# A change to a kernel

A Trainium2 kernel in Tile. Each change is traced through the code before it is run; then its result is given, and at the end why.

## The inputs

From the reference program:

~~~python
D_MODEL = 1024
BATCH = 1
SEQ = 256
DEPTH = 2
SSM_WIDTH = 512
SSM_GROUP = 16
SSM_GROUPS = SSM_WIDTH // SSM_GROUP
SSM_STATE = 64
LOG_DT_MIN = math.log(1e-3)
LOG_DT_MAX = math.log(1e-1)
ATTN_HEADS = 8
HEAD_DIM = 64
ATTN_WIDTH = ATTN_HEADS * HEAD_DIM
Q_BLOCK = 128
D_FF = 2816
FFN_RES = 0.5
N_SUB = 3
RMS_EPS = 1e-6
IN_WIDTH = SSM_WIDTH + 3 * ATTN_WIDTH + ATTN_HEADS + 2 * D_MODEL
kernel_name = "hybrid_s5_fox_macaron_adaln"
_drawn_inputs = setup_inputs
def setup_inputs(seed: int = 0) -> dict:
    key = jax.random.key(seed)
    ks = jax.random.split(key, 24)
    f32 = jnp.float32
    nrm = lambda k, shape, s: jax.random.normal(k, shape, f32) * s
    D, G, P, N = D_MODEL, SSM_GROUPS, SSM_STATE, SSM_GROUP
    a_im_init = jnp.pi * jnp.arange(P, dtype=f32)
    return {
        "x": nrm(ks[0], (BATCH, SEQ, D), 1.0),
        "c": nrm(ks[1], (BATCH, D), 1.0),
        "mod_w": nrm(ks[2], (DEPTH, D, N_SUB * 3 * D), 0.5 * D ** -0.5),
        "mod_b": nrm(ks[3], (DEPTH, N_SUB * 3 * D), 0.01),
        "norm_pre": 1.0 + nrm(ks[4], (DEPTH, N_SUB, D), 0.02),
        "norm_post": 1.0 + nrm(ks[5], (DEPTH, N_SUB, D), 0.02),
        "ffn_w_in": nrm(ks[6], (DEPTH, 2, D, 2 * D_FF), D ** -0.5),
        "ffn_w_out": nrm(ks[7], (DEPTH, 2, D_FF, D), D_FF ** -0.5),
        "mix_w_in": nrm(ks[8], (DEPTH, D, IN_WIDTH), D ** -0.5),
        "forget_b": 3.0 + nrm(ks[9], (DEPTH, ATTN_HEADS), 0.5),
        "ssm_a_re": -0.5 + nrm(ks[10], (DEPTH, G, P), 0.01),
        "ssm_a_im": a_im_init + nrm(ks[11], (DEPTH, G, P), 0.01),
        "ssm_log_dt": jax.random.uniform(ks[12], (DEPTH, G), f32, LOG_DT_MIN, LOG_DT_MAX),
        "ssm_b_re": nrm(ks[13], (DEPTH, G, P, N), (2 * N) ** -0.5),
        "ssm_b_im": nrm(ks[14], (DEPTH, G, P, N), (2 * N) ** -0.5),
        "ssm_c_re": nrm(ks[15], (DEPTH, G, N, P), (2 * P) ** -0.5),
        "ssm_c_im": nrm(ks[16], (DEPTH, G, N, P), (2 * P) ** -0.5),
        "ssm_d": nrm(ks[17], (DEPTH, SSM_WIDTH), 1.0),
        "glu_w": nrm(ks[18], (DEPTH, SSM_WIDTH, 2 * D), SSM_WIDTH ** -0.5),
        "attn_w_out": nrm(ks[19], (DEPTH, ATTN_WIDTH, D), ATTN_WIDTH ** -0.5),
        "mix_w_out": nrm(ks[20], (DEPTH, D, D), D ** -0.5),
    }
def setup_inputs(seed=0):
    import zlib
    import numpy as np
    out = dict(_drawn_inputs(seed))
    spreads = {}
    factors = {'mod_b': 2.841,
     'norm_pre': 4.477,
     'norm_post': 5.63,
     'ssm_a_re': 64.0,
     'ssm_a_im': 27.776,
     'ssm_log_dt': 30.368,
     'ssm_b_re': 38.92,
     'ssm_b_im': 39.496,
     'ssm_c_re': 37.52,
     'ssm_c_im': 38.72}
    for name, (base, spread) in spreads.items():
        noise = np.random.default_rng([zlib.crc32(name.encode()), seed]).standard_normal(out[name].shape)
        drawn = base * np.exp(spread * noise) if base else spread * noise
        out[name] = __import__('jax').numpy.asarray(drawn.astype(out[name].dtype))
    for name, factor in factors.items():
        out[name] = (out[name] * factor).astype(out[name].dtype)
    return out
~~~

## The kernel

This version passes the check below. Parts that the changes do not touch are left out, as marked.

~~~python
import inspect
import numpy as np
import concourse.bacc as bacc
import concourse.bass as bass
import concourse.tile as tile
from concourse import bass_utils, mybir
F32 = mybir.dt.float32
F32R = mybir.dt.float32r
I32 = mybir.dt.int32
AF = mybir.ActivationFunctionType
ALU = mybir.AluOpType
AX = mybir.AxisListType
P = 128
D = 1024
SEQ = 256
NL = 2
FF = 2816
NU = FF // 256
TAIL = 4
H = 8
DH = 64
EPS = 1e-6
ROOT = 32.0
NEG = -1e30
MAGIC = 12582912.0
RAW = 11
SLOTS = 42
AHEAD = 6
HELD = 4
DEEP = 10
SPREAD = ((0, -4), (14, -10), (4, -12))
HOLD = 0.6
KEPT = {"ffn": 10, "mix0": 7, "mix1": 23, "mix2": 22, "mix3": 14, "mix4": 11}
TABLES = (11, 8)
TICKS = (1, 2)
FIRST = 1
TURN = 0.8
SLACK = 0.3
HASTE = 0.9
NEAR = 1
LATER = 4
SCAN, GELU, MERGE, TR = 0.5, 0.95, 0.5, 1.5
ENG = {mybir.EngineType.PE, mybir.EngineType.DVE, mybir.EngineType.Activation, mybir.EngineType.SP, mybir.EngineType.Pool}
CHUNK = {"u": 0, "q": 512, "k": 1024, "v": 1536, "ga0": 2056, "ga1": 2568, "gb0": 3080, "gb1": 3592}
def sub_weights(l, s, first=False):
    if s != 1:
        f = s // 2
        fi = lambda i: [("fi", l, f, i, j) for j in range(4)]
        fo = lambda i: [("fo", l, f, 2 * i), ("fo", l, f, 2 * i + 1)]
        if first:
            out = []
            for i in range(4, NU):
                out += fo(i - 4) + fi(i)
        else:
            out = fi(0) + fi(1)
            for i in range(2, NU):
                out += fi(i)
                if i - 2 < NU - TAIL:
                    out += fo(i - 2)
        for i in range(NU - TAIL, NU):
            out += fo(i)
        return out
    out = []
    for c in ("v", "ga0", "q", "k", "u", "ga1", "gb0", "gb1"):
        out += [("mi", l, c, j) for j in range(4)]
    out += [("ao", l, k) for k in range(4)]
    for n in range(2):
        out += [("gl", l, n, k) for k in range(4)]
    out += [("mo", l, k) for k in range(8)]
    return out
def vec(l, s, r):
    return [("mod", l, s, r, b) for b in range(8)]
def stream_order():
    order = []
    first = [("mod", 0, 0, r, k) for k in range(8) for r in (1, 0)]
    order += first[0:2] + [("fi", 0, 0, 0, 0)] + first[2:4]
    for n in range(1, 16):
        order += [("fi", 0, 0, n % 4, n // 4)] + first[3 + n:4 + n]
    mods = [
        vec(0, 0, 2) + vec(0, 1, 1) + vec(0, 1, 0),
        vec(0, 2, 1) + vec(0, 2, 0) + vec(0, 1, 2),
        vec(1, 0, 1) + vec(1, 0, 0) + vec(0, 2, 2) + vec(1, 1, 1),
        vec(1, 1, 0) + vec(1, 0, 2) + vec(1, 1, 2),
        [],
        vec(1, 2, 2),
    ]
    mods[2] += vec(1, 2, 1) + vec(1, 2, 0)
    for g in range(6):
        l, s = divmod(g, 3)
        w = sub_weights(l, s, g == 0)
        m = mods[g]
        lo, hi = SPREAD[0 if g == 0 else 1 + s % 2]
        hi += len(w)
        at = [lo + (hi - lo) * i // len(m) for i in range(len(m))]
        n = 0
        for i, key in enumerate(w):
            while n < len(m) and at[n] <= i:
                order.append(m[n])
                n += 1
            order.append(key)
        assert n == len(m)
    return order
class Timed:
    def __init__(self, plan, name, eng):
        self.plan, self.name, self.eng = plan, name, eng
    def __getattr__(self, op):
        f = getattr(self.eng, op)
        def call(*a, **k):
            r = f(*a, **k)
            outs = [k.get("out", a[0] if a else None), k.get("accum_out")]
            aps = [x for x in (*a, *k.values()) if isinstance(x, bass.AP)]
            self.plan.issue(self.name, op, [x for x in outs if isinstance(x, bass.AP)], aps, a)
            return r
        return call
class Task:
    def __init__(self, plan, gen, rank):
        self.plan, self.gen, self.rank, self.done = plan, gen, rank, False
        plan.tasks.append(self)
        self.at = 0.0
        plan.run(self)
    def request(self):
        return self.eng, self.at
    def run(self):
        self.eng = None
        try:
            self.eng, *deps = next(self.gen)
            if self.eng == "wait":
                self.on = deps[0]
            else:
                self.at = self.plan.ready(deps)
        except StopIteration:
            self.done, self.eng = True, None
            self.at = max(self.plan.clk[e] for e in ("dve", "act")) + self.plan.LATENCY
            self.plan.tasks.remove(self)
class Plan:
    LATENCY = 0.2
    DRAIN = 0.12
    SETS = {AF.Silu: 0, AF.Exp: 1, AF.Gelu_apprx_tanh: 2}
    def __init__(self):
        self.clk = dict.fromkeys(("pe", "dve", "act", "pool", "dma"), 0.0)
        self.times, self.tasks, self.untimed = {}, [], set()
        self.busy = False
        self.floor, self.set, self.last = None, 0, set()
    def ready(self, deps, eng=None):
        at = lambda t, e: 0.0 if e == eng else t
        return max((d if isinstance(d, float) else at(*self.times.get(d.tensor.name, (0.0, eng))) for d in deps),
                   default=0.0)
    def cost(self, eng, op, outs, aps):
        n = max(x.free_size() for x in (outs or aps))
        if eng == "pe":
            if op == "transpose":
                return 0.107
            r = aps[-1]
            c = r.free_size() / 2400
            return max(c, 0.107) if r.dtype == F32R else max(4 * c, 0.214)
        if eng == "dve":
            return 0.07 + n / 960
        if eng == "act":
            return (0.1 if len(aps) < 3 else 0.18) + n / 1200
        if eng == "pool":
            return 0.4 + n / 400
        return n * 4 * P / 360e3
    def issue(self, eng, op, outs, aps, args=()):
        t = max(self.clk[eng], self.ready([x for x in aps if x.tensor.name not in self.untimed], eng))
        if eng == "dma":
            t = max(t, self.clk["pe"] if self.floor is None else self.floor)
        if eng == "dve":
            if any(x.tensor.name in self.last for x in aps[len(outs):]):
                t += self.DRAIN
            self.last = {x.tensor.name for x in outs}
        t += self.cost(eng, op, outs, aps)
        if eng == "act":
            new = self.SETS.get(args[2], self.set)
            t += 1.28 * (new != self.set)
            self.set = new
        self.clk[eng] = t
        for x in outs:
            self.times[x.tensor.name] = t + (2.0 if eng == "dma" else self.LATENCY), eng
        if eng == "pe":
            self.pace()
    def run(self, task):
        busy, self.busy = self.busy, True
        task.run()
        self.busy = busy
    def pick(self, until):
        now = self.clk["pe"]
        best, soon = None, {}
        for t in sorted(self.tasks, key=lambda t: t.rank):
            eng, at = t.request()
            if eng == "wait" and t.on.done:
                return t
            if eng in (None, "pe", "wait"):
                continue
            at = max(at, self.clk[eng])
            if t.rank <= 0:
                soon[eng] = min(at, soon.get(eng, at))
            elif soon.get(eng, 1e9) < max(at, now) + HOLD:
                continue
            at = max(at, now)
            if at <= until and (best is None or at < best[0]):
                best = at, t
        return best and best[1]
    def pace(self):
        while not self.busy:
            t = self.pick(self.clk["pe"])
            if t is None:
                return
            self.run(t)
    def advance(self, cond):
        while not cond():
            t = self.pick(1e9)
            assert t is not None
            self.run(t)
    def finish(self, task):
        while not task.done:
            if task.eng == "pe":
                self.clk["pe"] = max(self.clk["pe"], task.at)
                self.run(task)
            elif task.eng == "wait":
                self.finish(task.on)
                self.run(task)
            else:
                self.advance(lambda: task.done or task.eng in ("pe", "wait"))
    def tick(self, most=9):
        for t in list(self.tasks):
            eng, at = t.request()
            if eng == "pe" and at <= self.clk["pe"] + 0.2 and most:
                self.run(t)
                most -= 1
class Part:
    def __init__(self, plan, request, run, rank):
        self.request, self.run, self.get_rank = request, run, rank
        plan.tasks.append(self)
    rank = property(lambda self: self.get_rank())
class Later:
    def __init__(self, plan, vector):
        self.plan, self.vector, self.ops = plan, vector, []
    def __getattr__(self, op):
        return lambda *a, **k: self.ops.append((getattr(self.vector, op), a, k))
    def run(self):
        end = 0.0
        while self.ops:
            if self.plan.clk["dve"] >= end:
                yield "dve",
                end = self.plan.clk["dve"] + TURN
            f, a, k = self.ops.pop(0)
            f(*a, **k)
            f = a = k = None
    def mix(self, a, b):
        na, nb = len(a), len(b)
        i = j = 0
        while i < na or j < nb:
            if j == nb or i < na and i * nb <= j * na:
                self.ops.append(a[i])
                i += 1
            else:
                self.ops.append(b[j])
                j += 1
    def take(self):
        ops, self.ops = self.ops, []
        return ops
class Stream:
    def __init__(self, kb, ws, order):
        self.kb, self.ws, self.order, self.plan = kb, ws, order, kb.plan
        self.dma = 0
        self.kept = KEPT["ffn"]
        self.hurry, self.over = None, []
        self.raw, self.mods, self.split = [], [], []
        self.live, self.fresh = {}, set()
        ahead = lambda: 0.4 if len(self.fresh) < NEAR else 1 if len(self.fresh) < AHEAD else 4
        Part(self.plan, self.hi_at, self.hi, ahead)
        Part(self.plan, self.lo_at, self.lo, ahead)
        Part(self.plan, self.mod_at, self.mod, self.mod_rank)
    def pump(self, most=None):
        kb, most = self.kb, most or RAW
        while self.dma < len(self.order) and len(self.raw) + len(self.mods) < most and self.used() < self.room():
            key = self.order[self.dma]
            t = kb.r4(f"raw{self.dma}")
            self.plan.floor = self.over[-DEEP] if len(self.over) >= DEEP else 0.0
            kb.nc.sync.dma_start(t, self.ws[self.dma])
            self.plan.floor = None
            (self.mods if key[0] == "mod" else self.raw).append((key, t))
            self.dma += 1
    def used(self):
        return len(self.raw) + len(self.mods) + 2 * (len(self.live) + len(self.split))
    def room(self):
        return SLOTS - self.kept - (TABLES[self.kb.stage] if self.kb.stage is not None else 0)
    def hi_at(self):
        if not self.raw or self.used() >= self.room() and len(self.fresh) + len(self.split) > 1:
            return None, 0.0
        return "act", self.plan.ready([self.raw[0][1]])
    def hi(self):
        key, t = self.raw.pop(0)
        hi = self.kb.r4("hi", F32R)
        self.kb.nc.scalar.activation(hi, t, AF.Copy)
        self.split.append((key, t, hi))
        self.pump()
    def lo_at(self):
        return ("dve", self.plan.ready([self.split[0][2]])) if self.split else (None, 0.0)
    def lo(self):
        key, t, hi = self.split.pop(0)
        lo = self.kb.r4("lo", F32R)
        self.kb.nc.vector.tensor_tensor(lo, t, hi, op=ALU.subtract)
        self.live[key] = hi, lo
        self.fresh.add(key)
        self.over.append(self.plan.clk["dve"])
    def mod_at(self):
        return ("dve", self.plan.ready([self.mods[0][1]])) if self.mods else (None, 0.0)
    def mod_rank(self):
        if self.mods and self.mods[0][0][1:3] == (0, 0) and self.mods[0][0][4] < FIRST:
            return 0
        return self.hurry if self.hurry is not None else 1 if len(self.mods) >= HELD else 3
    def mod(self):
        self.kb.mod_piece(*self.mods.pop(0))
        self.over.append(self.plan.clk["dve"])
        self.pump()
    def need(self, key):
        if key not in self.live:
            self.plan.advance(lambda: key in self.live)
        self.fresh.discard(key)
        return self.live[key]
    def done(self, key):
        del self.live[key]
        self.pump()
class Engines:
    def __init__(self, plan, nc):
        self.tensor = Timed(plan, "pe", nc.tensor)
        self.vector = Timed(plan, "dve", nc.vector)
        self.scalar = Timed(plan, "act", nc.scalar)
        self.gpsimd = Timed(plan, "pool", nc.gpsimd)
        self.sync = Timed(plan, "dma", nc.sync)
        self.raw = nc
class Kern:
    def __init__(self, tc, I, out, order):
        self.plan = Plan()
        self.tc, self.nc, self.I, self.out = tc, Engines(self.plan, tc.nc), I, out
        self.rows, self.vecs, self.xr, self.stage, self.bt = {}, {0, 1}, {}, None, None
        self.order = order
        self.n = 0
    def r4(self, name, dtype=F32, shape=(P, D)):
        self.n += 1
        return self.r4p.tile(list(shape), dtype, tag="r4", name=f"{name}_{self.n}")
    def sm(self, name, w=16):
        self.n += 1
        return self.smp.tile([P, 16], F32, tag="sm", name=f"{name}_{self.n}")[:, 0:w]
    def psum(self, name):
        self.n += 1
        return self.psp.tile([P, D], F32, tag="ps", name=f"{name}_{self.n}")
    def task(self, gen, rank=0):
        return Task(self.plan, gen, rank)
    def finish(self, task):
        self.plan.finish(task)
    def tick(self, most=9):
        self.plan.tick(most)
    def mm3(self, out, lh, ll, rh, rl, first, last):
        mm = self.nc.tensor.matmul
        mm(out, lh, rh, start=first, stop=False)
        mm(out, lh, rl, start=False, stop=False)
        mm(out, ll, rh, start=False, stop=last)
# ... lines 360 to 377 left out
    def mod_finish(self, l, s, r, bs):
        v = self.nc.vector
        i, n = 9 * l + 3 * s + r, 3 * l + s
        at = lambda t, k: t[:, 8 * k + bs.start:8 * k + bs.stop]
        col = at(self.mc, i)
        v.tensor_tensor(col, col, at(self.mb, i), op=ALU.add)
        if r == 1:
            v.scalar_tensor_tensor(col, col, 1.0, at(self.npre, n), op0=ALU.add, op1=ALU.mult)
        elif r == 2:
            v.scalar_tensor_tensor(col, col, 1.0 if s == 1 else 0.5, at(self.npost, n), op0=ALU.mult, op1=ALU.mult)
    def mod_rows(self, i):
        nc = self.nc
        n = 8 if i == 17 else 24
        yield "pe", self.plan.clk["dve"] + 0.2
        ps = self.psum("gT")
        nc.tensor.transpose(ps[0:n, 0:P], self.mc[:, 8 * i:8 * i + n], self.ident)
        t = self.r4("gT")
        nc.vector.tensor_copy(t[0:n, 0:P], ps[0:n, 0:P])
        nc.sync.dma_start(self.scr[("g", i)], t[0:n, 0:P])
# ... lines 397 to 409 left out
    def sumsq(self, src, junk, name):
        ss = self.sm(name)
        self.nc.scalar.activation(junk, src, AF.Square, accum_out=ss[:, 0:1])
        return ss
    def rstd(self, ss):
        g = self.nc.gpsimd
        g.tensor_scalar(ss[:, 1:2], ss[:, 0:1], D * EPS, None, op0=ALU.add)
        g.tensor_tensor(ss[:, 2:3], ss[:, 1:2], self.mhalf, op=ALU.pow)
        return ss[:, 2:3]
    def chain(self, m, y, rows, xn):
# ... lines 420 to 427 left out
        nc.vector.scalar_tensor_tensor(self.x[m], t, r, self.x[m], op0=ALU.mult, op1=ALU.add)
        if len(rows) == 1:
            nc.sync.dma_start(self.out[m], self.x[m])
            return
# ... lines 432 to 435 left out
    def x_need(self, m, k):
        if (m, k) not in self.xr:
            self.plan.advance(lambda: (m, k) in self.xr)
        return self.xr[m, k]
    def x_parts(self, m, k):
        for i in (0, 1) if m is None else (m,):
            t = self.x_need(i, k)
            self.plan.clk["pe"] = max(self.plan.clk["pe"], t)
        i = slice(0, 2) if m is None else m
        return self.xh[:, i, k, :], self.xl[:, i, k, :]
    def x_done(self, m, k):
        self.xr[m, k] = self.plan.clk["dve"] + self.plan.LATENCY
# ... lines 448 to 459 left out
        def split():
            for k in range(8):
                yield "dve", hi[k]
                sl = slice(k * P, k * P + P)
                nc.vector.scalar_tensor_tensor(self.xl[:, m, k, :], pt[:, sl], self.mc[:, c + k:c + k + 1],
                                               self.xh[:, m, k, :], op0=ALU.add, op1=ALU.subtract)
                self.x_done(m, k)
# ... lines 467 to 499 left out
    def ffn_in(self, units):
        l, f = self.l, self.s // 2
        pss = {i: self.psum(f"f{i}") for i in units}
        for j in range(4):
            for i in units:
# ... lines 505 to 514 left out
                if j == 3:
                    self.ht[i] = self.task(self.ffn_act(i, pss.pop(i)))
                elif len(units) == 1 and i > 5 and j in TICKS and self.settled(i - 1):
                    self.tick(1)
                self.st.done(key)
# ... lines 520 to 532 left out
    def settled(self, i):
        t = self.ht.get(i)
        return not isinstance(t, Task) or t.done
    def unit(self, i):
        if isinstance(self.ht[i], Task):
            self.finish(self.ht[i])
        return self.ht[i]
# ... lines 540 to 560 left out
        def act():
            hm = h[:, 256 * m:256 * m + 256]
            yield "act", ps
            nc.scalar.activation(hm, o[:, 0:256], AF.Silu)
            yield "dve", h
            nc.vector.tensor_tensor(hm, hm, o[:, 256:512], op=ALU.mult)
# ... lines 567 to 577 left out
        def split():
            ht = self.r4("ht", F32R)
            src = ps.rearrange("p (m f t) -> p m f t", m=2, f=4)[:, :, 0:2, :]
            hi, lo = (ht[:, 512 * c:512 * c + 512].rearrange("p (f m t) -> p m f t", f=2, m=2) for c in range(2))
            yield "act", ps
            nc.scalar.activation(hi, src, AF.Copy)
            yield "dve", ht
            nc.vector.tensor_tensor(lo, src, hi, op=ALU.subtract)
            self.ht[i] = ht
        self.ht[i] = self.task(split())
    def out_piece(self, y, lh, ll, w, first, last):
        mm = self.nc.tensor.matmul
        wh, wl = w
        for n in range(2):
            mm(y[:, 512 * n:512 * n + 512], lh, wh[:, 512 * n:512 * n + 512], start=first, stop=False)
        for n in range(2):
            mm(y[:, 512 * n:512 * n + 512], lh, wl[:, 512 * n:512 * n + 512], start=False, stop=False)
        for n in range(2):
            mm(y[:, 512 * n:512 * n + 512], ll, wh[:, 512 * n:512 * n + 512], start=False, stop=last)
    def ffn_out(self, i, ms):
        l, f = self.l, self.s // 2
        ht = self.unit(i)
        for c in range(2):
            key = ("fo", l, f, 2 * i + c)
            w = self.st.need(key)
            if c == 1 and len(ms) == 2:
                self.tick()
            for m in ms:
# ... lines 606 to 612 left out
    def ffn_begin(self, hook):
        self.fps, self.ht = {}, {}
        self.ffn_nat(0, 0)
        self.ffn_nat(1, 0, hook)
    def ffn_outs(self, i):
        if i == 0:
            self.y = [self.psum("y0"), self.psum("y1")]
        self.ffn_out(i, [0, 1])
# ... lines 621 to 651 left out
    def ffn_tail(self, m, hook=None):
        if m == 1 and hook is None:
            self.ffn_end(self.last)
            return
        for i in range(NU - TAIL, NU):
            self.ffn_out(i, [m])
            if hook and i > NU - TAIL:
                hook(i == NU - 1)
# ... lines 660 to 693 left out
    def end_half(self, n, y, t, ss, row):
        nc = self.nc
        w = slice(512 * n, 512 * n + 512)
        yield "act", y
        nc.scalar.activation(t[:, w], y, AF.Square, accum_out=ss[n][:, 0:1])
        yield "dve", y, row
        nc.vector.tensor_tensor(t[:, w], y, row[:, w], op=ALU.mult)
# ... lines 701 to 748 left out
    def mix_vg(self, m, hook=None):
        nc = self.nc
        h = slice(512 * m, 512 * m + 512)
        for c, ps in zip(("v", "ga0"), self.pvg):
            self.proj_nat(ps[:, h], c, m, hook if c == "ga0" else None)
            if c == "v":
                nc.scalar.activation(self.v[:, h], ps[:, h], AF.Copy)
            else:
                nc.scalar.activation(self.sga[0][:, h], ps[:, h], AF.Tanh, scale=0.5)
    def mix_begin(self, hook):
        self.st.kept = KEPT["mix0"]
        self.v = self.r4("v")
        self.pvg = [self.psum(c) for c in ("v", "ga0")]
        self.sga = [self.r4("sga0")]
        self.sgb = []
        self.mix_vg(0, hook)
    def gates(self, c, tiles):
        ps = self.psum(c)
        yield from self.proj_both(ps, c)
        t = self.r4(c)
        self.nc.scalar.activation(t, ps, AF.Tanh, scale=0.5)
        tiles.append(t)
    def fill(self, cond, begun=False):
        while self.fillers and not cond() and (self.begun() or not begun):
            self.fill_one()
    def fill_one(self):
        if next(self.fillers[0], True):
            self.fillers.pop(0)
    def begun(self):
        return self.fillers and inspect.getgeneratorstate(self.fillers[0]) == inspect.GEN_SUSPENDED
    def past(self, task):
        return lambda: task.done and task.at <= self.plan.clk["pe"] + SLACK
    def there(self, *tiles):
        return lambda: self.plan.ready(tiles) <= self.plan.clk["pe"] + SLACK
    def scratch_in(self, name, key):
        t = self.r4(name)
        self.nc.sync.dma_start(t, self.scr[key])
        return t
# ... lines 787 to 805 left out
        def transposes(j):
            if j == 1:
                for m in range(2):
                    nc.tensor.transpose(pf[:, 512 + 8 * m:520 + 8 * m], ft[0:8, P * m:P * m + P], self.ident[0:8, 0:8])
                forget.append(self.task(self.log_sigmoid(pf[:, 512:528], lf)))
# ... lines 811 to 847 left out
        self.at = self.r4("ath", F32R), self.r4("atl", F32R)
# ... lines 849 to 890 left out
        def chunks(dt, u):
            ys.append(self.psum("ys"))
            for j in range(16):
                mm(ys[0][:, 64 * j:64 * j + 64], dt[j // 8][:, sl(j)], u[:, 64 * j:64 * j + 64],
                   start=j % 8 == 0, stop=False)
            yield True
# ... lines 897 to 935 left out
        self.at = self.nb = self.v = None
# ... lines 937 to 960 left out
    def load_tables(self):
        bt = [[self.scratch_in("bt", ("bt", self.l, c, h)) for h in range(2)] for c in range(2)]
        dt = [self.r4("d") for h in range(2)]
        for h in range(2):
            j = 16 * self.l + 8 * h
            self.nc.sync.dma_start(dt[h].rearrange("p (j x) -> p j x", j=8), self.scr["d"][:, j:j + 8, :])
        self.bt = bt, dt
        self.st.kept = KEPT["mix1"]
# ... lines 969 to 981 left out
    def forget_rows(self, ps):
        nc = self.nc
        nc.tensor.transpose(ps[0:16, 512:640], self.cq, self.ident)
        ct = self.r4("cumt")
        nc.vector.tensor_scalar(ct[0:16, 0:P], ps[0:16, 512:640], -1.0, None, op0=ALU.mult)
        row = self.scr[("nb", self.l)]
        nc.sync.dma_start(row, ct[0:16, 0:P])
        flat = row.rearrange("(m h) s -> m (h s)", m=2)
        self.nb = [self.r4(n) for n in ("nbd0", "nbp", "nbd1")]
        nc.sync.dma_start(self.nb[1], flat[0:1, :].to_broadcast([P, D]))
        nc.sync.dma_start(self.nb[2], flat[1:2, :].to_broadcast([P, D]))
    def gate_b(self, m, yb):
        for n in range(2):
            yield "dve", yb
            sb = self.sgb[n][:, 512 * m:512 * m + 512]
            self.nc.vector.scalar_tensor_tensor(sb, sb, 1.0, yb[:, 512 * n:512 * n + 512], op0=ALU.add, op1=ALU.mult)
    def merge(self, n, z):
        nc = self.nc
        for m, ps in z.items():
            yield "act", ps
            t = self.r4("tz")[:, 0:512]
            sa, sb = (g[n][:, 512 * m:512 * m + 512] for g in (self.sga, self.sgb))
            nc.scalar.activation(t, ps[:, 512:1024], AF.Tanh, scale=0.5)
            yield "dve", t
            nc.vector.scalar_tensor_tensor(t, t, 1.0, ps[:, 0:512], op0=ALU.add, op1=ALU.mult)
            nc.vector.scalar_tensor_tensor(sa, sa, 1.0, t, op0=ALU.add, op1=ALU.mult)
            nc.vector.scalar_tensor_tensor(sa, sa, 0.5, sb, op0=ALU.mult, op1=ALU.add)
# ... lines 1009 to 1024 left out
    def log_sigmoid(self, ps, out):
# ... lines 1026 to 1030 left out
        ps = None
        v.scalar_tensor_tensor(a, x, -1.0, x, op0=ALU.mult, op1=ALU.max)
        yield from v.run()
        yield "act", a
# ... lines 1035 to 1047 left out
    def mask_nb(self):
        tt = self.nc.vector.tensor_tensor
        d0, p, d1 = (t.rearrange("p (h s) -> p h s", h=H) for t in self.nb)
        mask = self.mask[:, None, :].to_broadcast([P, H, P])
        for o, i in ((d0, p), (d1, d1)):
            yield "dve", i
            tt(o, i, mask, op=ALU.add)
    def scan(self, vr, vi, cs, out):
# ... lines 1056 to 1069 left out
        while ops:
            o, a, b, op = ops.pop(0)
            self.inputs = len(ops) > 8
            yield "dve", a, b
            if op is None:
# ... lines 1075 to 1105 left out
    def softmax(self, jt, ps, lg):
# ... lines 1107 to 1118 left out
        lv = lg.rearrange("p (h s) -> p h s", h=2)
        nc.vector.tensor_reduce(st[:, 0:2], lv[:, :, 0:128], op=ALU.max, axis=AX.X)
        nc.vector.tensor_reduce(st[:, 2:4], lv[:, :, 128:384], op=ALU.max, axis=AX.X)
        nc.vector.tensor_scalar(st[:, 4:8], st[:, 0:4], -1.0, None, op0=ALU.mult)
        yield "act", st
# ... lines 1124 to 1136 left out
    def probs_t(self, sc):
        nc = self.nc
        ps, lg, softmax = sc
        self.finish(softmax)
        for h in range(2):
            for b in range(3):
                o = slice(512 * h + 128 * b, 512 * h + 128 * b + 128)
                nc.tensor.transpose(ps[:, o], lg[:, o], self.ident)
        v2 = lambda t: t.rearrange("p (h s) -> p h s", h=2)[:, :, 0:384]
        nc.scalar.activation(v2(lg), v2(ps), AF.Copy)
# ... lines 1147 to 1156 left out
        def split():
            src = ps.rearrange("p (m t) -> p m t", m=2)[:, :, 384:512]
            oh, ol = (t[:, 256 * jt:256 * jt + 256].rearrange("p (m t) -> p m t", m=2) for t in self.at)
            yield "act", ps
            nc.scalar.activation(oh, src, AF.Copy)
            yield "dve", self.plan.clk["act"] + self.plan.LATENCY
            nc.vector.tensor_tensor(ol, src, oh, op=ALU.subtract)
        return self.task(split(), 0.2)
    def s5_scalars(self):
        v = Later(self.plan, self.nc.vector)
        W = 32
        T = self.r4("s5t").rearrange("p (n w) -> p n w", w=W)
        used = [0]
        def new():
            used[0] += 1
            return T[:, used[0] - 1, :]
# ... lines 1173 to 1175 left out
        A, S, M = ALU.add, ALU.subtract, ALU.mult
        are, aim, ldt = (self.s5p[:, i, :] for i in range(3))
# ... lines 1178 to 1180 left out
        def exp(out, x):
            k, r, p, t4 = x1, x2, x3, x4
            ts(r, x, -87.0, ALU.max, 88.0, ALU.min)
            ts(k, r, 1.4426950408889634, M, MAGIC + 127.0, A)
            ts(t4, k, MAGIC + 127.0, S)
# ... lines 1186 to 1197 left out
        def part1():
            ts(lre, are, -1e-4, ALU.min)
            exp(dt, ldt)
        def part1e():
            tt(e, lre, dt, M)
            exp(e, e)
        def part2():
# ... lines 1205 to 1213 left out
            stt(mm_, t3, -4.0, k, M, A)
            stt(t3, mm_, -1.0, mm_, M, ALU.max)
            ts(t4, t3, -1.0, M, 2.0, A)
            ts(t3, t3, -1.0, M, 1.0, A)
# ... lines 1218 to 1234 left out
        def cmul(ore, oim, a, b, t1=t1, t2=t2, t3=t3, t4=t4):
            tt(t1, a[0], b[0], M)
            tt(t2, a[1], b[1], M)
            tt(t3, a[0], b[1], M)
            tt(t4, a[1], b[0], M)
            tt(ore, t1, t2, S)
            tt(oim, t3, t4, A)
        LP, NP_, LI = self.spw[:, 0], self.spw[:, 1], self.spw[:, 2]
        def neg(o, a):
            ts(o, a, -1.0, M)
        def powers(i):
            return LP[:, i, :], LI[:, i, :]
# ... lines 1247 to 1285 left out
        def part6():
            for n, src in enumerate((LP, LI, self.spw[:, 3])):
                for i in range(3):
                    v.tensor_copy(self.srv[:, n, i, :], src[:, 2 - i, :])
        def part(*fs):
            for f in fs:
                f()
            return v.take()
# ... lines 1294 to 1298 left out
        v.mix(b, c)
        v.mix(d, e_)
        yield from v.run()
    def s5_w(self, l):
        v = Later(self.plan, self.nc.vector)
        M, A, S = ALU.mult, ALU.add, ALU.subtract
        c, s, tm = self.r4("wc"), self.r4("ws"), self.r4("wt")
        cv, sv = (t.rearrange("p (j c) -> p j c", j=16) for t in (c, s))
        p = self.r4("pw")[:, 0:256].rearrange("p (n j) -> p n j", j=16)
        v.memset(cv[:, :, 0:1], 1.0)
        v.memset(sv[:, :, 0:1], 0.0)
        tt = lambda o, a, b, op: v.tensor_tensor(o, a, b, op=op)
        pr, pi = self.sw4[:, 0, 16 * l:16 * l + 16], self.sw4[:, 1, 16 * l:16 * l + 16]
        done = v.take()
        for i in range(6):
            n = 1 << i
            br, bi = (a[:, :, None].to_broadcast([P, 16, n]) for a in (pr, pi))
            t = tm[:, 0:16 * n].rearrange("p (j c) -> p j c", j=16)
            t2 = tm[:, 512:512 + 16 * n].rearrange("p (j c) -> p j c", j=16)
            c0, s0 = cv[:, :, 0:n], sv[:, :, 0:n]
            c1, s1 = cv[:, :, n:2 * n], sv[:, :, n:2 * n]
            tt(c1, c0, br, M)
            tt(t, s0, bi, M)
            tt(s1, c0, bi, M)
            tt(t2, s0, br, M)
            tt(c1, c1, t, S)
            tt(s1, s1, t2, A)
            large = v.take()
            if i < 5:
                a, b, x, y = (p[:, 4 * (i % 2) + d, :] for d in range(4))
                tt(x, pr, pr, M)
                tt(y, pi, pi, M)
                tt(b, pr, pi, M)
                tt(a, x, y, S)
                tt(b, b, b, A)
                tt(x, a, a, M)
                tt(y, b, b, M)
                tt(x, x, y, A)
                v.tensor_scalar(x, x, -0.5, 1.5, op0=M, op1=A)
                tt(a, a, x, M)
                tt(b, b, x, M)
                pr, pi = a, b
            small = v.take()
            v.mix(large, small)
            done += v.take()
        v.ops = done
        yield from v.run()
        self.spill(("w", l, 0), c)
        self.spill(("w", l, 1), s)
        self.stage = None
    def spill(self, key, t, cols=slice(0, D)):
        self.nc.sync.dma_start(self.scr[key][:, cols], t)
    def expand(self, dst, src, neg=0):
        for g in range(2):
            yield "act", src
            self.nc.scalar.activation(dst[:, :, :, g, :], src, AF.Copy, scale=self.half[:, 2 * neg + g:2 * neg + g + 1])
    def s5_load(self, l):
        self.bc = self.r4("bc")
        self.nc.sync.dma_start(self.bc, self.I["s5bc"][l])
    def s5_b(self, l):
        v = self.nc.vector
        M, A = ALU.mult, ALU.add
        bb, tm = self.r4("bb"), self.r4("bt")
        v3 = lambda t, c: t[:, 256 * c:256 * c + 256].rearrange("p (j n) -> p j n", j=16)
        sh = [P, 16, 16]
        q = [self.sq[:, i, 16 * l:16 * l + 16, None].to_broadcast(sh) for i in range(3)]
        br, bi, t = v3(self.bc, 0), v3(self.bc, 1), v3(tm, 0)
        r, i = v3(bb, 0), v3(bb, 1)
        yield "dve", self.bc
        v.tensor_tensor(r, br, q[0], op=M)
        v.tensor_tensor(t, bi, q[2], op=M)
        v.tensor_tensor(r, r, t, op=A)
        yield "dve",
        v.tensor_tensor(i, br, q[1], op=M)
        v.tensor_tensor(t, bi, q[0], op=M)
        v.tensor_tensor(i, i, t, op=A)
        out = [self.r4(n).rearrange("p (j s n) -> p j s n", j=16, s=4) for n in ("bpr", "bpi")]
        yield from self.powers(out, 0, 3, (r, i), [self.srv[:, n, :, 16 * l:16 * l + 16] for n in (0, 2, 1, 0)], tm)
        yield "dve",
        for c, src in ((0, r), (1, i)):
            v.tensor_copy(out[c][:, :, 3, :], src)
        self.bd = []
        for c in range(2):
            self.bd.append([])
            for h in range(2):
                d = self.r4("bd")
                yield from self.expand(d.rearrange("p (j s g n) -> p j s g n", j=8, s=4, g=2),
                                       out[c][:, 8 * h:8 * h + 8])
                self.bd[c].append(d)
    def powers(self, out, s0, n, src, pw, tm):
        tt = self.nc.vector.tensor_tensor
        sh = [P, 16, n, 16]
        t = tm[:, 0:256 * n].rearrange("p (j s n) -> p j s n", j=16, s=n)
        w = [a.rearrange("p s j -> p j s")[:, :, :, None].to_broadcast(sh) for a in pw]
        v = [a[:, :, None, :].to_broadcast(sh) for a in src]
        for c in range(2):
            o = out[c][:, :, s0:s0 + n, :]
            yield "dve",
            tt(o, v[0], w[2 * c], op=ALU.mult)
            yield "dve",
            tt(t, v[1], w[2 * c + 1], op=ALU.mult)
            yield "dve",
            tt(o, o, t, op=ALU.add)
    def s5_bt(self, l):
        nc = self.nc
        for c in range(2):
            for h in range(2):
                yield "pe", self.bd[c][h]
                ps = self.psum("bT")
                for j in range(8):
                    s = slice(P * j, P * j + P)
                    nc.tensor.transpose(ps[:, s], self.bd[c][h][:, s], self.ident)
                t = self.r4("bT")
                nc.scalar.activation(t, ps, AF.Copy)
                self.spill(("bt", l, c, h), t)
                ps = t = None
    def s5_c(self, l):
        v3 = lambda c: self.bc[:, 512 + 256 * c:768 + 256 * c].rearrange("p (j n) -> p j n", j=16)
        self.cp = [self.r4(n).rearrange("p (j s n) -> p j s n", j=16, s=4) for n in ("cpr", "cpi")]
        yield from self.powers(self.cp, 0, 4, (v3(0), v3(1)), [self.spw[:, n, :, 16 * l:16 * l + 16] for n in (0, 3, 3, 1)],
                    self.r4("ct"))
    def s5_cq(self, l, qd):
        cd = []
        for c in range(2):
            d = self.r4("cd")[:, 0:640].rearrange("p (j s g n) -> p j s g n", j=4, s=5, g=2)
            src = self.bc[:, 512 + 256 * c:768 + 256 * c].rearrange("p (j s n) -> p j s n", j=16, s=1)
            js = slice(4 * qd, 4 * qd + 4)
            yield from self.expand(d[:, :, 0:1], src[:, js], neg=c)
            yield from self.expand(d[:, :, 1:5], self.cp[c][:, js])
            cd.append(d)
        for c, d in enumerate(cd):
            o = self.scr[("c", l, c, qd // 2)].rearrange("p (j x) -> p j x", j=8)[:, 4 * (qd % 2):4 * (qd % 2) + 4, :]
            self.nc.sync.dma_start(o, d[:, :, 1:5].rearrange("p j s g n -> p j (s g n)"))
        return cd
    def s5_d(self, l, qd, kt, bd, cd):
        nc = self.nc
        mm = nc.tensor.matmul
        yield "pe", *cd
        ps = self.psum("D")
        for j in range(4):
            jj = 4 * qd + j
            for c in range(2):
                lhs = bd[c][jj // 8][:, P * (jj % 8) + 96:P * (jj % 8) + 128]
                mm(ps[32 * j:32 * j + 32, 0:P], lhs, cd[c][:, j, 0:4].rearrange("p s g n -> p (s g n)"),
                   start=c == 0, stop=c == 1)
        k = kt[:, P * qd:P * qd + P]
        nc.scalar.activation(k, ps[:, 0:P], AF.Copy)
        ps = None
        yield "dve", kt
        nc.vector.scalar_tensor_tensor(k[:, 0:32], self.consts["i32"], self.consts["dsk"][:, 4 * l + qd:4 * l + qd + 1],
                                       k[:, 0:32], op0=ALU.mult, op1=ALU.add)
    def s5_place(self, l, kt):
        k = kt.rearrange("p (q x) -> p q x", q=4)
        d = self.scr["d"][:, 16 * l:16 * l + 16, :].rearrange("p (q j) x -> p q j x", q=4)
        for s in range(4):
            for j in range(4):
                self.nc.sync.dma_start(d[32 * s:32 * s + 32, :, j, 32 * s:], k[32 * j:32 * j + 32, :, 0:P - 32 * s])
    def s5_tables(self, l):
        if l == 0:
            z = self.r4("zero")
            self.nc.gpsimd.memset(z[:, 0:96], 0.0)
            for s in range(1, 4):
                self.nc.sync.dma_start(self.scr["d"][32 * s:32 * s + 32, :, 0:32 * s],
                                       z[32 * s:32 * s + 32, None, 0:32 * s].to_broadcast([32, 32, 32 * s]))
            z = None
            yield "wait", self.scalars
        self.stage = 0
        self.s5_load(l)
        yield from self.s5_b(l)
        bt = self.task(self.s5_bt(l), self.tables.rank)
        yield from self.s5_c(l)
        kt = self.r4("kt")[:, 0:512]
        ds = []
        for q in range(4):
            if q > 1:
                yield "wait", ds[q - 2]
            cd = yield from self.s5_cq(l, q)
            ds.append(self.task(self.s5_d(l, q, kt, self.bd, cd), self.tables.rank))
            cd = None
        for t in (*ds[2:], bt):
            yield "wait", t
        self.s5_place(l, kt)
        kt = self.bd = self.cp = self.bc = None
        if self.s == 1:
            self.load_tables()
        self.stage = 1
        self.phases = self.task(self.s5_w(l), self.tables.rank)
    def run(self):
        tc, nc, I = self.tc, self.nc, self.I
        pool = tc.tile_pool
        with (tc.manual_schedule(engines=ENG), pool(name="cst", bufs=1) as cst, pool(name="r4p", bufs=SLOTS) as self.r4p,
              pool(name="smp", bufs=16) as self.smp,
              pool(name="psp", bufs=4, space=bass.MemoryType.PSUM) as self.psp):
            self.mhalf = cst.tile([P, 1], F32, name="mhalf")
            self.x = [cst.tile([P, D], F32, name=f"x{m}") for m in range(2)]
            self.xh = cst.tile([P, 2, 8, P], F32R, name="xh")
            self.xl = cst.tile([P, 2, 8, P], F32R, name="xl")
            self.crow = cst.tile([P, D], F32, name="crow")
            self.ident = cst.tile([P, P], F32, name="ident")
            cols = cst.tile([P, 244], F32, name="cols")
            small = cst.tile([P, 56], F32, name="small")
            cm = cst.tile([P, 3, P], F32, name="cm")
            self.s5p = cst.tile([P, 3, 32], F32, name="s5p")
            self.spw = cst.tile([P, 4, 4, 32], F32, name="spw")
            self.srv = cst.tile([P, 3, 3, 32], F32, name="srv")
            self.sq = cst.tile([P, 3, 32], F32, name="sq")
            self.sw4 = cst.tile([P, 2, 32], F32, name="sw4")
            self.sr4 = cst.tile([P, 2, 16], F32, name="sr4")
            self.mc = cst.tile([P, 144], F32, name="mc")
            self.plan.untimed = {t.tensor.name for t in (self.xh, self.xl, self.mc)}
            wfh = cst.tile([P, 2, 64], F32R, name="wfh")
            wfl = cst.tile([P, 2, 64], F32R, name="wfl")
            crow, one = self.r4("c0"), self.r4("one")
            nc.sync.dma_start(crow[0:1, :], I["c"])
            nc.sync.dma_start(self.x[0], I["x"][0])
            nc.sync.dma_start(self.ident, I["cm"][:, 3, :])
            nc.sync.dma_start(self.x[1], I["x"][1])
            self.st = Stream(self, I["ws"], self.order)
            self.st.pump(2)
            nc.sync.dma_start(cols, I["cols"])
            nc.sync.dma_start(self.s5p, I["s5p"])
            self.st.pump()
            self.mb, self.npre, self.npost = cols[:, 0:144], cols[:, 144:192], cols[:, 192:240]
            self.half = cols[:, 240:244]
            self.consts = {"dsk": small[:, 0:8], "fb": small[:, 8:24], "i32": small[:, 24:56]}
            self.tri, self.ones, self.mask = (cm[:, i, :] for i in range(3))
            nc.gpsimd.memset(self.mhalf, -0.5)
            self.scr = {"d": tc.dram_tile([P, 32, P], F32, name="sd")}
            for l in range(2):
                for h in range(2):
                    for c in range(2):
                        self.scr[("bt", l, c, h)] = tc.dram_tile([P, D], F32, name=f"sbt{l}{c}{h}")
                        self.scr[("c", l, c, h)] = tc.dram_tile([P, D], F32, name=f"sc{l}{c}{h}")
                    self.scr[("w", l, h)] = tc.dram_tile([P, D], F32, name=f"sw{l}{h}")
                self.scr[("nb", l)] = tc.dram_tile([16, P], F32, name=f"snb{l}")
                for r in range(3):
                    i = 9 * l + 3 * r + 2
                    self.scr[("g", i)] = tc.dram_tile([8 if i == 17 else 24, P], F32, name=f"sg{i}")
            self.plan.busy = True
            nc.gpsimd.memset(one[0:1, 0:P], 1.0)
            nc.scalar.activation(self.crow[:, 0:1], self.mhalf, AF.Silu)
            ps = self.psum("c")
            for h in range(2):
                nc.tensor.matmul(ps[:, 512 * h:512 * h + 512], one[0:1, 0:P], crow[0:1, 512 * h:512 * h + 512],
                                 start=True, stop=True)
            xn = [self.r4("xn") for m in range(2)]
            ss = [self.sumsq(self.x[0], xn[0], "ssx"), self.sm("ssx")]
            nc.scalar.activation(self.crow, ps, AF.Silu)
            nc.vector.scalar_tensor_tensor(xn[1], self.x[1], 1.0, self.x[1], op0=ALU.mult, op1=ALU.mult,
                                           accum_out=ss[1][:, 0:1])
            pt = [self.psum("xnt").rearrange("p (k m t) -> p k m t", k=4, m=2) for _ in range(2)]
            for m in range(2):
                r = self.rstd(ss[m])
                nc.vector.tensor_scalar(xn[m], self.x[m], r, None, op0=ALU.mult)
                for k in range(8):
                    nc.tensor.transpose(pt[k // 4][:, k % 4, m, :], xn[m][:, k * P:k * P + P], self.ident)
            self.xnt = [self.r4("xnt").rearrange("p (k m t) -> p k m t", k=4, m=2) for _ in range(2)]
            def keep(h, src):
                yield "act", src
                nc.scalar.activation(self.xnt[h], src, AF.Copy)
            for h in range(2):
                self.task(keep(h, pt[h]), h)
            nc.gpsimd.tensor_scalar(cols[:, 144:240], cols[:, 144:240], ROOT, None, op0=ALU.mult)
            ss = ps = pt = xn = crow = one = None
            self.plan.busy = False
            nc.sync.dma_start(small, I["small"])
            nc.sync.dma_start(cm, I["cm"][:, 0:3, :])
            def forget_w():
                wf = self.r4("wf")[:, 0:128].rearrange("p (l n) -> p l n", l=2)
                nc.sync.dma_start(wf, I["wf"])
                yield "act", wf
                nc.scalar.activation(wfh, wf, AF.Copy)
                yield "dve", wfh
                nc.vector.tensor_tensor(wfl, wf, wfh, op=ALU.subtract)
            self.forget_w = forget_w
            self.scalars = self.task(self.s5_scalars(), TR)
            for l in range(2):
                self.consts[f"wf{l}"] = wfh[:, l, :], wfl[:, l, :]
            xn = [None, None]
            for g in range(6):
                self.l, self.s = l, s = divmod(g, 3)
                nxt = divmod(g + 1, 3) if g < 5 else None
                begin, body, tail = ((self.ffn_begin, self.ffn_body if g else self.ffn_first, self.ffn_tail) if s != 1 else
                                     (self.mix_begin, self.mix_body, self.mix_tail))
                if g:
                    begin(self.hook(chain, lambda: self.pre_split(1, xn[1], l, s)))
                body()
                if s == 0 and l == 1:
                    self.finish(self.tables)
                    self.finish(self.phases)
                rows = self.load_rows()
                self.st.kept = KEPT["ffn"]
                self.last = rows[0] if nxt is None else None
                tail(0)
                xn = [self.r4(f"xn{m}") for m in range(2)]
                chain = self.task(self.chain(0, self.y[0], rows, xn[0]))
                tail(1, self.hook(chain, lambda: self.pre_split(0, xn[0], *nxt)) if nxt else None)
                if nxt:
                    chain = self.task(self.chain(1, self.y[1], rows, xn[1]))
                self.y = rows = None
            self.finish(chain)
    def hook(self, task, go):
        state = [False]
        def call(last):
            if state[0]:
                return
            if not last and not (task.done and task.at <= self.plan.clk["pe"]):
                return
            self.finish(task)
            go()
            state[0] = True
        return call
def piece(a, key):
    kind, l = key[0], key[1]
    if kind == "mod":
        _, _, s, r, k = key
        v = 3 * s + r
        return a["mod_w"][l, :, D * v + P * k:D * v + P * k + P].T
    if kind == "fi":
        _, _, f, i, j = key
        w = a["ffn_w_in"][l, f, 256 * j:256 * j + 256].reshape(2, P, 2, FF)[:, :, :, 256 * i:256 * i + 256]
        return w.transpose(1, 0, 2, 3).reshape(P, D)
    if kind == "fo":
        _, _, f, k = key
        return a["ffn_w_out"][l, f, P * k:P * k + P]
    if kind == "mi":
        _, _, c, j = key
        w = a["mix_w_in"][l, 256 * j:256 * j + 256, CHUNK[c]:CHUNK[c] + 512].reshape(2, P, 512)
        return w.transpose(1, 0, 2).reshape(P, D)
    if kind == "gl":
        _, _, n, k = key
        w = a["glu_w"][l, P * k:P * k + P].reshape(P, 2, D)[:, :, 512 * n:512 * n + 512]
        return w.reshape(P, D)
    name = "attn_w_out" if kind == "ao" else "mix_w_out"
    k = key[2]
    return a[name][l, P * k:P * k + P]
def layout(a, order):
    f32 = np.float32
    ws = np.empty((len(order), P, D), f32)
    for i, key in enumerate(order):
        ws[i] = piece(a, key)
    col = lambda t, n: t.reshape(n, 8, P).transpose(2, 0, 1).reshape(P, 8 * n)
    i = np.arange(P)
    half = np.stack([i < 64, i >= 64], axis=1).astype(f32)
    cols = np.concatenate([col(a["mod_b"], 18), col(a["norm_pre"], 6), col(a["norm_post"], 6), half, -half], axis=1)
    small = np.empty((P, 56), f32)
    small[:, 0:8] = a["ssm_d"].reshape(8, P).T
    small[:, 8:24] = a["forget_b"].reshape(1, 16)
    small[:, 24:56] = np.tile(np.eye(32), (4, 1))
    cm = np.stack([i[:, None] <= i[None, :], np.ones((P, P)),
                   np.where(i[None, :] <= i[:, None], 0.0, NEG), np.eye(P)], axis=1).astype(f32)
    gp = lambda t: t.reshape(NL, 16, P).transpose(2, 0, 1).reshape(P, 32)
    ldt = np.broadcast_to(a["ssm_log_dt"][:, :, None], (NL, 32, 64))
    s5p = np.stack([gp(a["ssm_a_re"]), gp(a["ssm_a_im"]), gp(ldt)], axis=1)
    wf = a["mix_w_in"][:, :, 2048:2056].reshape(NL, 8, P, 8).transpose(2, 0, 1, 3).reshape(P, NL, 64)
    bt = lambda t: t.reshape(NL, 16, P, 16).transpose(0, 2, 1, 3).reshape(NL, P, 256)
    ct = lambda t: bt(np.ascontiguousarray(t.transpose(0, 1, 3, 2)))
    s5bc = np.concatenate([bt(a["ssm_b_re"]), bt(a["ssm_b_im"]), ct(a["ssm_c_re"]), ct(a["ssm_c_im"])], axis=2)
    out = {
        "ws": ws, "small": small, "cols": cols, "cm": cm, "s5p": s5p, "wf": wf, "c": a["c"],
        "x": a["x"].reshape(2, P, D), "s5bc": s5bc,
    }
    return {k: np.ascontiguousarray(v, dtype=f32) for k, v in out.items()}
def kernel(**inputs):
    a = {k: np.asarray(v) for k, v in inputs.items()}
    order = stream_order()
    ins = layout(a, order)
    nc = bacc.Bacc("TRN2", target_bir_lowering=False, num_devices=1)
    I = {k: nc.dram_tensor(k, list(v.shape), F32, kind="ExternalInput").ap() for k, v in ins.items()}
    out = nc.dram_tensor("out", [2, P, D], F32, kind="ExternalOutput")
    with tile.TileContext(nc) as tc:
        Kern(tc, I, out.ap(), order).run()
    if not nc.is_finalized():
        nc.finalize()
    res = bass_utils.run_bass_kernel_spmd(nc, [ins], [0])
    return np.asarray(res.results[0]["out"]).reshape(1, SEQ, D)
~~~

## The check

Each version is built for the chip and then run in the instruction-level simulator with its race detector on. The run must end, and the outputs must be finite and agree with the reference within bounds. A version can fail by a data race, a semaphore race, a deadlock, NaN or inf, wrong values, a read of memory that it has not written, or a refusal by the build. The simulator fills memory that was never written with NaN and refuses most reads of bytes that still belong to an earlier tile. Tile gives a tile its slot at its first write; tiles of one tag take their slots in the order in which the code first writes them, while other ready work may be reordered; a deadlock over slots is found when the kernel is built.

## Change 1, to the kernel above

~~~diff
--- before.py
+++ after.py
@@ -134,7 +134,7 @@
             self.plan.tasks.remove(self)
 class Plan:
     LATENCY = 0.2
-    DRAIN = 0.12
+    DRAIN = 0.03
     SETS = {AF.Silu: 0, AF.Exp: 1, AF.Gelu_apprx_tanh: 2}
     def __init__(self):
         self.clk = dict.fromkeys(("pe", "dve", "act", "pool", "dma"), 0.0)
@@ -149,14 +149,14 @@
         n = max(x.free_size() for x in (outs or aps))
         if eng == "pe":
             if op == "transpose":
-                return 0.107
+                return 0.109
             r = aps[-1]
             c = r.free_size() / 2400
-            return max(c, 0.107) if r.dtype == F32R else max(4 * c, 0.214)
+            return c + 0.0125 if r.dtype == F32R else max(4 * c, 0.224)
         if eng == "dve":
-            return 0.07 + n / 960
+            return 0.155 + n / 960
         if eng == "act":
-            return (0.1 if len(aps) < 3 else 0.18) + n / 1200
+            return (0.19 if len(aps) < 3 else 0.28) + n / 1200
         if eng == "pool":
             return 0.4 + n / 400
         return n * 4 * P / 360e3
@@ -1489,7 +1489,6 @@
         with (tc.manual_schedule(engines=ENG), pool(name="cst", bufs=1) as cst, pool(name="r4p", bufs=SLOTS) as self.r4p,
               pool(name="smp", bufs=16) as self.smp,
               pool(name="psp", bufs=4, space=bass.MemoryType.PSUM) as self.psp):
-            self.mhalf = cst.tile([P, 1], F32, name="mhalf")
             self.x = [cst.tile([P, D], F32, name=f"x{m}") for m in range(2)]
             self.xh = cst.tile([P, 2, 8, P], F32R, name="xh")
             self.xl = cst.tile([P, 2, 8, P], F32R, name="xl")
@@ -1506,6 +1505,7 @@
             self.sr4 = cst.tile([P, 2, 16], F32, name="sr4")
             self.mc = cst.tile([P, 144], F32, name="mc")
             self.plan.untimed = {t.tensor.name for t in (self.xh, self.xl, self.mc)}
+            self.mhalf = cst.tile([P, 1], F32, name="mhalf")
             wfh = cst.tile([P, 2, 64], F32R, name="wfh")
             wfl = cst.tile([P, 2, 64], F32R, name="wfl")
             crow, one = self.r4("c0"), self.r4("one")
~~~

### Trace

1. The hunks, in order.
- `DRAIN` goes from 0.12 to 0.03. It is added in `Plan.issue` to the modelled DVE clock when an input was the previous DVE output. No buffer is named.
- `cost` for "pe": transpose 0.107 to 0.109; F32R matmul `max(c, 0.107)` to `c + 0.0125`; fp32 floor 0.214 to 0.224.
- `cost` for "dve": fixed term 0.07 to 0.155. For "act": 0.1/0.18 to 0.19/0.28.
- `self.mhalf = cst.tile([P, 1], ...)` moves below `self.mc` and `self.plan.untimed`, same pool, shape and name.

2. `mhalf`. Is it used before the new line? The first printed use is `nc.gpsimd.memset(self.mhalf, -0.5)`, well below it. The reads are the `AF.Silu` into `self.crow[:, 0:1]` and the `pow` in `rstd`, both after the memset. `untimed` lists `xh`, `xl`, `mc` only. The slot is given at the first write, which has not moved, and the size is unchanged. This hunk is inert.

3. New costs with numbers. F32R matmul with N=512: c = 0.2133, old 0.213, new 0.226. N=256: old 0.107, new 0.119. N=128: c = 0.053, old 0.107, new 0.066. DVE with n=1024: 1.137 to 1.222. DVE with n=32 and a dependent input, as in `s5_scalars`: 0.07+0.033+0.12 = 0.223 to 0.155+0.033+0.03 = 0.218; independent: 0.103 to 0.188. ACT with n=1024, two operands: 0.953 to 1.043. So `hi` and `lo` of each weight piece cost about 0.09 more each.

4. What the clocks feed. `Timed.call` runs `r = f(*a, **k)` first and then `plan.issue`. No operand, shape or `start`/`stop` flag in the printed lines is computed from a cost. The clocks steer `pick`, `pace`, `tick`, `Later.run` (`TURN`), `past`, `there` and `hook`. They decide the order in which the instructions are traced, and `tc.manual_schedule(engines=ENG)` surrounds all of it. The kernel writes no semaphore itself; Tile derives waits from the traced order. Build legality of operands is untouched.

5. Can a new order trace a reader before its writer? Printed guards:
- Weights: `need` does `advance(lambda: key in self.live)`, and `lo` sets `self.live[key]` after tracing both halves.
- `xh`/`xl`: `x_need` advances until `(m, k) in self.xr`, set by `x_done` after the write.
- `unit` calls `finish` on a task; `probs_t` calls `self.finish(softmax)`; `hook` calls `self.finish(task)` before `go()` even on the `last` call.
- `s5_tables` has `yield "wait", self.scalars`, `ds[q - 2]`, `(*ds[2:], bt)`; `pick` and `finish` run such a task only once `t.on.done`.
These are logical conditions, independent of times. One branch depends on timing: `if self.s == 1: self.load_tables()`. The other path lies in `mix_body`, which is left out. `mod_rows` yields only on a time before reading `self.mc`; its start is in lines left out.

6. PSUM slots. `psp` has `bufs=4`, each tile [128, 1024] fp32 = 4 KiB per partition, two banks; the Trainium skill, "PSUM — Partial Sum Buffer", gives eight banks of 2 KiB, so four tiles fill it. In the FFN, `y0` and `y1` stay live from `ffn_outs(0)` to the tail, leaving two slots. Background tasks `s5_bt` ("bT"), `s5_d` ("D") and `mod_rows` ("gT") take slots when `tick` finds `at <= clk["pe"] + 0.2`. Can such a first write wait on a slot whose release is traced later on the same engine? "bT" and "gT" are evacuated in the same step that writes them, and "D" is copied and dropped (`ps = None`) before the next yield. With `y0`, `y1`, `f{i}` and `f{i-1}` live, the call is `j in TICKS and self.settled(i - 1)`, then `self.tick(1)`; `settled` tests `t.done`, not a time, so that guard survives the retiming.

7. `r4` slots. `SLOTS = 42`; `pump` stops at `used() < room()`, with `room()` = 42 − kept − tables. FFN without tables: 32. With `stage = 0`: 42 − 10 − 11 = 21. In "mix1" with stage 1: 42 − 23 − 8 = 11. The counts are taken at trace time from live lists, so they follow the new order. Among the leaks that remain: `hi_at` exceeds the room when `len(self.fresh) + len(self.split) <= 1`, and `self.stage` can jump from None to 0 while the stream holds up to 32. `s5_scalars` ends at a different point now, so this overlap shifts. The peak of tiles outside the stream sits in `ffn_body`, `ffn_first` and `mix_body`, left out, so the total cannot be formed.

8. Weighing. No fault is certain on the printed lines. The possible ones rank as: a slot deadlock in "r4" or "ps" found at build, through the shifted table tasks; below it a read of `self.mc` or the scratch tables traced ahead of its writer. The riskiest moved access is the "bT"/"D" PSUM write from `tick`, closed by `self.settled(i - 1)`; the stream is held by `used() < self.room()`. The forecast is a pass, with deadlock the main alternative.

Verdict before the run: it passes the check (chance of passing: 62 in 100).

### Result

The version deadlocked.

~~~text
DeadlockException: Deadlock detected!
Tile bpi_396_2667 (needed by I-2671, InstTensorTensor from kernel.py::109) is waiting for a slot of tag 'r4' of pool 'r4p' (bufs=42); all of that tag's slots are held by bb_393_2658, bc_392_2656, bpr_395_2666, bt_394_2659, hi_341_2348, hi_350_2408, hi_353_2418, hi_358_2447, hi_365_2519, hi_367_2527, hi_370_2539, hi_374_2555, hi_377_2567, hi_380_2579, hi_382_2588, hi_386_2606, lo_357_2442, lo_360_2460, lo_361_2468, lo_363_2512, lo_372_2544, lo_373_2552, raw128_343_2374, raw129_351_2410, raw131_359_2449, raw133_366_2521, raw134_368_2529, raw136_371_2541, raw138_376_2565, raw139_378_2569, raw141_ [cut]
If the tiles on a line above must be live at the same time, raise bufs= for their tag or give some of them another tag.
  line 1669, in kernel: with tile.TileContext(nc) as tc:
~~~

## Trying a fix

Step 7 found this leak: `self.stage` goes from None to 0 while the stream is still full. Here `bc`, `bb`, `bt` and `bpr` already hold slots, twelve `hi`, the printed `lo` and the `raw128` onward tiles hold most others (list cut), and `bpi` finds none of 42.

~~~diff
--- before.py
+++ after.py
@@ -338,4 +338,6 @@
         self.order = order
         self.n = 0
+    eng = None
+    done = property(lambda self: self.st.used() <= self.st.room())
     def r4(self, name, dtype=F32, shape=(P, D)):
         self.n += 1
@@ -1455,4 +1457,5 @@
                 self.nc.sync.dma_start(d[32 * s:32 * s + 32, :, j, 32 * s:], k[32 * j:32 * j + 32, :, 0:P - 32 * s])
     def s5_tables(self, l):
+        self.stage = 0
         if l == 0:
             z = self.r4("zero")
@@ -1463,5 +1466,6 @@
             z = None
             yield "wait", self.scalars
-        self.stage = 0
+        while not self.done:
+            yield "wait", self
         self.s5_load(l)
         yield from self.s5_b(l)
~~~

The reservation now starts before the wait for `self.scalars`, so the stream shrinks early, and no table tile is taken until `used() <= room()`. `pick` resumes the wait once that holds. The risks are a later table start that meets the mixer's own tiles in left-out lines, and the stage itself: `bc`, four `bd`, two `cp`, `kt`, four `cd` and one `bT` make 13 against the 11 reserved. Slack in `kept` likely covers that, so a pass is somewhat likelier than not. Chance of passing: 60 in 100.

The patched version passed the check.

The run confirms the reservation and the wait together, not either alone; the patched version was not run on a chip. The patch cures the fault for the check: the stream has drained to the lowered room before `s5_load` takes `bc`. That the 13 tiles counted against 11 reserved slots fit beside the mixer's own tiles rests on left-out lines; only the run shows it. "no table tile is taken until" is not exact: `z = self.r4("zero")` comes before the wait. In the printed lines `load_tables` still raises `kept` to `KEPT["mix1"]` with nothing that drains the stream first, a place to check.

## Why change 1 failed

The rule comes from the check: slots of a tag go out at first write in code order. Lowering `room()` stops further loads and frees nothing already held, so a reservation protects only once the stream has drained to it. Before the change the same jump was in the code. In the printed lines nothing but the plan's timing protected it: when the scalars ended, the stream was likely less full or fewer other tiles were held.

On a chip. The build stops while the instructions are being ordered, so no program exists and nothing reaches a chip.

The trace in hindsight. Step 7 named the cause and then left it with "the total cannot be formed". The budgets could be added from printed lines: 32 + 10 + 11 = 53 against 42. Its "up to 32" was also too low once `mix_begin` sets `KEPT["mix0"]`: the limit there is 42 − 7 = 35, and the sum is again 35 + 7 + 11 = 53.

Step 8 then wrote "the stream is held by `used() < self.room()`", against step 7. That test stops `pump` and evicts nothing. Step 3's figures do not settle which way the end of `s5_scalars` moves. `Plan.issue` compares tensor names, so an op that reads a slice of the one tile `T` right after another slice of it was written counts as dependent, even where `v.mix` interleaves the two; it goes from 0.223 to 0.218.

Step 6 showed a guard for `self.tick(1)` only; `self.tick()` in `ffn_out` has no `settled` test around it in the printed lines, so step 8's "closed by `self.settled(i - 1)`" does not cover that call. The printed part of the message names no "ps" tile. The other leak that step 7 names, in `hi_at`, also stands in the patched version, which passed.

To carry over. When a change retimes a trace-time planner that shares one pool tag between a prefetch stream and background tasks, find each line where a reservation switches on and add the stream's limit before the switch to all reservations after it. A sum above `bufs` means that the pool can fill, unless the code waits for the stream to drain or the reservations exceed what is really held. A full pool only waits where a holder can still be released before the waiting write goes on; where none can, the build deadlocks. If only timing decides between the two, the check stays open.
